# A change to a kernel

A Trainium2 kernel in Tile. Each change is traced through the code before it is run; then its result is given, and at the end why.

## The inputs

From the reference program:

~~~python
D_MODEL = 1024
BATCH = 1
SEQ = 256
DEPTH = 1
RET_HEADS = 4
RET_DV = D_MODEL // RET_HEADS
RET_DK = RET_DV // 2
RET_CHUNK = 128
SC_WIDTH = D_MODEL
CONV_WIDTH = 3
NSA_DH = 64
NSA_HEADS = D_MODEL // NSA_DH
NSA_KV_HEADS = 4
NSA_HPG = NSA_HEADS // NSA_KV_HEADS
CMP_BLOCK = 32
CMP_STRIDE = 16
CMP_HIDDEN = 256
SLC_BLOCK = 64
N_SELECT = 16
WINDOW = 512
Q_CHUNK = 64
D_FF = ((8 * D_MODEL // 3 + 127) // 128) * 128
N_BRANCH = 3
EPS = 1e-6
NEG = -1e30
FORCE = 1e6
RET_QK_W = RET_HEADS * RET_DK
RET_V_W = RET_HEADS * RET_DV
NSA_Q_W = NSA_HEADS * NSA_DH
NSA_KV_W = NSA_KV_HEADS * NSA_DH
IN_SPLITS = (RET_QK_W, RET_QK_W, RET_V_W, RET_V_W, SC_WIDTH, SC_WIDTH, SC_WIDTH,
             NSA_Q_W, 6 * NSA_KV_W, 3 * NSA_HEADS, N_BRANCH * D_MODEL)
IN_WIDTH = sum(IN_SPLITS)
IN_OFFSETS = tuple(np.cumsum(IN_SPLITS)[:-1].tolist())
kernel_name = 'hybrid_retention_shortconv_nsa_block'
_drawn_inputs = setup_inputs
def setup_inputs(seed: int = 0) -> dict:
    key = jax.random.key(seed)
    ks = jax.random.split(key, 17)
    nrm = jax.random.normal
    f32 = jnp.float32
    return {
        'x': nrm(ks[0], (BATCH, SEQ, D_MODEL), f32),
        'attn_norm_w': 1.0 + 0.02 * nrm(ks[1], (DEPTH, D_MODEL), f32),
        'w_in': nrm(ks[2], (DEPTH, D_MODEL, IN_WIDTH), f32) * D_MODEL ** -0.5,
        'ret_norm_w': 1.0 + 0.02 * nrm(ks[3], (DEPTH, RET_V_W), f32),
        'w_ret_out': nrm(ks[4], (DEPTH, RET_V_W, D_MODEL), f32) * RET_V_W ** -0.5,
        'sc_conv_w': nrm(ks[5], (DEPTH, CONV_WIDTH, SC_WIDTH), f32) * CONV_WIDTH ** -0.5,
        'w_sc_out': nrm(ks[6], (DEPTH, SC_WIDTH, D_MODEL), f32) * SC_WIDTH ** -0.5,
        'nsa_cmp_pos': 0.02 * nrm(ks[7], (DEPTH, 2, CMP_BLOCK, NSA_DH), f32),
        'nsa_cmp_w1': nrm(ks[8], (DEPTH, 2, CMP_BLOCK * NSA_DH, CMP_HIDDEN), f32) * (CMP_BLOCK * NSA_DH) ** -0.5,
        'nsa_cmp_w2': nrm(ks[9], (DEPTH, 2, CMP_HIDDEN, NSA_DH), f32) * CMP_HIDDEN ** -0.5,
        'w_nsa_out': nrm(ks[10], (DEPTH, NSA_Q_W, D_MODEL), f32) * NSA_Q_W ** -0.5,
        'w_mix_out': nrm(ks[11], (DEPTH, D_MODEL, D_MODEL), f32) * D_MODEL ** -0.5,
        'ffn_norm_w': 1.0 + 0.02 * nrm(ks[12], (DEPTH, D_MODEL), f32),
        'w_ffn_up': nrm(ks[13], (DEPTH, D_MODEL, 2 * D_FF), f32) * D_MODEL ** -0.5,
        'ffn_conv_w': nrm(ks[14], (DEPTH, CONV_WIDTH, 2 * D_FF), f32) * CONV_WIDTH ** -0.5,
        'w_ffn_down': nrm(ks[15], (DEPTH, D_FF, D_MODEL), f32) * D_FF ** -0.5,
        'final_norm_w': 1.0 + 0.02 * nrm(ks[16], (D_MODEL,), f32),
    }
def setup_inputs(seed=0):
    import zlib
    import numpy as np
    out = dict(_drawn_inputs(seed))
    spreads = {}
    factors = {'ret_norm_w': 8.0, 'nsa_cmp_pos': 39.574, 'ffn_norm_w': 4.457, 'final_norm_w': 8.161}
    for name, (base, spread) in spreads.items():
        noise = np.random.default_rng([zlib.crc32(name.encode()), seed]).standard_normal(out[name].shape)
        drawn = base * np.exp(spread * noise) if base else spread * noise
        out[name] = __import__('jax').numpy.asarray(drawn.astype(out[name].dtype))
    for name, factor in factors.items():
        out[name] = (out[name] * factor).astype(out[name].dtype)
    return out
~~~

## The kernel

This version passes the check below. Parts that the changes do not touch are left out, as marked.

~~~python
import math
from contextlib import ExitStack
import numpy as np
import concourse.bass as bass
import concourse.tile as tile
from concourse import mybir
from concourse._compat import with_exitstack
from concourse.masks import make_identity
F32 = mybir.dt.float32
F32R = mybir.dt.float32r
AF = mybir.ActivationFunctionType
OP = mybir.AluOpType
AX = mybir.AxisListType
PSUM = bass.MemoryType.PSUM
S = 256
D = 1024
KB = 8
NEG = -1e30
BIG = 3.0e38
EPS = 1e-6
NF = 22
RQ, RK, RV, RG = 0, 512, 1024, 2048
SB, SC, SX, NQ = 3072, 4096, 5120, 6144
KC, VC, KS, VS, KW, VW = 7168, 7424, 7680, 7936, 8192, 8448
NG, MG = 8704, 8752
CV_SC, CV_FC, CV_POS, CV_W2K, CV_W2V = 0, 24, 156, 188, 444
CV_N = 572
CM_Z, CM_T, CM_C0, CM_C1, CM_ANY, CM_BLK, CM_SEL = 0, 128, 384, 400, 416, 418, 422
CM_N = 486
HD = 64
# ... lines 31 to 43 left out
_ORDER = _schedule()
_INDEX = {k: i for i, k in enumerate(_ORDER)}
@with_exitstack
def kernel_body(
# ... lines 48 to 56 left out
    fin: bass.AP,
    cm: bass.AP,
    rc: bass.AP,
    out: bass.AP,
):
    nc = tc.nc
    V, A, T, G = nc.vector, nc.scalar, nc.tensor, nc.gpsimd
    def f32(ap):
        return ap.bitcast(F32)
    def pool(name, **kw):
        return tc.tile_pool(name=name, bufs=1, reuse_waits="tile", **kw)
    keep = ctx.enter_context(pool("keep"))
    wpool = ctx.enter_context(pool("wpool"))
    psum = ctx.enter_context(tc.tile_pool(name="psum", bufs=1, space=PSUM))
    mix_es = ctx.enter_context(ExitStack())
    def bank(tag):
        t = psum.tile([128, 512], F32, tag=tag, name=f"ps_{tag}", bufs=3 if tag == "mm" else 5)
        return t
    ident = keep.tile([128, 128], F32, name="ident")
    cvt = keep.tile([128, CV_N], F32, name="cvt")
    cmt = keep.tile([128, CM_N], F32, name="cmt")
    mhalf = keep.tile([128, 2], F32, name="mhalf")
    rethalf = keep.tile([128, 8], F32, name="rethalf")
    RAWB, SPB = 4, 5
    WARM = 8
    SIDE = 16
    def ring(p, nb, room=0):
        def get(o):
            o = min(o, room)
            return [p.tile([128, 1024 + room], F32R, tag=n, name=n, bufs=nb)[:, o : o + 1024] for n in ("whi", "wlo")]
        return [get] * nb
    splitters, count = ring(wpool, SPB, 4 * SIDE), [0]
    def raw_ring(n):
        return [wpool.tile([128, 1024], F32, tag="raw", name="raw", bufs=RAWB) for _ in range(n)]
    raws, loads = [raw_ring, raw_ring], [0]
    class Item:
        def __init__(self, srcs, consume, pull=0, side=0):
            self.srcs, self.consume, self.pull, self.side = srcs, consume, pull, side
            self.raw, self.parts = [], []
        def load(self):
            for (ap, n), r in zip(self.srcs, raws[loads[0] % len(raws)](len(self.srcs))):
                nc.sync.dma_start(r[:, :n], ap)
                self.raw.append(r)
            loads[0] += 1
        def split(self):
            for (ap, n), r in zip(self.srcs, self.raw):
                hi, lo = splitters[count[0] % len(splitters)](self.side)
                count[0] += 1
                A.copy(hi[:, :n], r[:, :n])
                V.tensor_sub(lo[:, :n], r[:, :n], f32(hi[:, :n]))
                self.parts.append((hi, lo))
    def halves(name, i):
        w = wp[_INDEX[(name, i)]]
        return [(w[:, 0:1024], 1024), (w[:, 1024:2048], 1024)]
    def then(it, f, before=False):
        old = it.consume
        def go(parts):
            if before:
                f()
            old(parts)
            if not before:
                f()
        it.consume = go
        return it
    def piece(name, i, consume, **kw):
        return Item(halves(name, i), consume, **kw)
    def mm(o, l, r, start, stop):
        return T.matmul(o, l, r, start=start, stop=stop, skip_group_check=True)
    def mm3(o, l, r, start, stop):
        (lh, ll), (rh, rl) = l, r
        mm(o, lh, rh, start, False)
        mm(o, lh, rl, False, False)
        mm(o, ll, rh, False, stop)
    pending = []
    def later(f):
        pending.append(f)
    def wait_pieces(n, f):
        later(f if n == 1 else lambda: wait_pieces(n - 1, f))
    def stream(items, gen=None, nxt=(), la=2, ls=1):
        n = len(items)
        items = items + list(nxt)
        for i in range(-la, n):
            if 0 <= i + la < len(items):
                for it in items[max(i, 0) : i + la + 1]:
                    if not it.raw:
                        it.load()
            if 0 <= i + ls < len(items) and not items[i + ls].parts:
                items[i + ls].split()
            if i < 0:
                continue
            due = pending[:]
            pending.clear()
            items[i].consume(items[i].parts)
            for f in due:
                f()
            for _ in range(items[i].pull):
                if gen is not None:
                    next(gen, None)
    WIDE = 288
    def f_consume(act, evac, enter=False):
        def go(parts):
            ah, al = act() if callable(act) else act
            ps = bank("mm")
            for b in range(2):
                hi, lo = parts[b]
                for k in range(KB):
                    c = slice(k * 128, (k + 1) * 128)
                    o = ps[:, b * 256 : (b + 1) * 256]
                    if enter and b == k == 0:
                        mm(ps[:, 0:WIDE], hi[:, c], ah.rearrange("p k t -> p (k t)")[:, 0:WIDE], True, False)
                    else:
                        mm(o, hi[:, c], ah[:, k, :], k == 0, False)
                    mm(o, hi[:, c], al[:, k, :], False, False)
                    mm(o, lo[:, c], ah[:, k, :], False, k == KB - 1)
            evac(ps)
        return go
    def t_pair(name, i0, act, evac, tag="mm", mid=None, **kw):
        st = {}
        def go(half):
            def run(parts):
                ah, al = act() if callable(act) else act
                for t in range(2):
                    if half == 0:
                        st[t] = bank(tag)
                    for q, (hi, lo) in enumerate(parts):
                        for kk in range(2):
                            k = half * 4 + q * 2 + kk
                            c = slice(kk * 512, (kk + 1) * 512)
                            a = slice(t * 128, (t + 1) * 128)
                            mm3(st[t], (ah[:, k, a], al[:, k, a]), (hi[:, c], lo[:, c]), k == 0, k == KB - 1)
                    if half == 1:
                        evac(t, st[t])
                    if half == 1 and t == 0 and mid is not None:
                        mid()
            return run
        return [piece(name, i0, go(0), **kw), piece(name, i0 + 1, go(1), **kw)]
    yp = mix_es.enter_context(pool("yp"))
    def shifted(tag, name, o):
        t = yp.tile([128, KB * S + 4 * SIDE], F32R, tag=tag, name=name)
        return t[:, o : o + KB * S].rearrange("p (k t) -> p k t", k=KB)
    hT = [shifted(n, n, 0) for n in ("hTh", "hTl")]
    M = []
    rstd = yp.tile([128, S], F32, name="rstd")
    ones = yp.tile([128, 128], F32, name="ones")
    x_s = yp.tile([128, HD + KB * S], F32, tag="ysch", name="xT_s")
    xT_s = x_s[:, HD:].rearrange("p (k t) -> p k t", k=KB)
    attn_w = x_s[:, 0:KB]
    xw = [yp.tile([128, KB, S], F32R, tag=n, name=n) for n in ("ynsah", "ynsal")]
    sq = yp.tile([128, KB, S], F32, tag="yscl", name="sq")
    nc.scalar.dma_start(x_s[:, 0 : HD + S], xh)
    V.memset(ones, 1.0)
    V.memset(mhalf, -0.5)
    yp.tile([128, 48], F32, name="line")
    warm = yp.tile([128, 2], F32, name="warm")
    A.activation(warm, mhalf, AF.Exp)
    pw = bank("aux")
    for _ in range(WARM):
        mm(pw[:, 0:128], ones, ones, True, True)
    make_identity(nc, ident)
    def attw(k):
        return attn_w[:, k : k + 1]
    def head_load(k0, k1):
        nc.sync.dma_start(xT_s[:, k0:k1, :], xT[:, k0:k1, :])
    def head_chunk(k0, k1):
        for k in range(k0, k1):
            A.activation(xw[0][:, k, :], xT_s[:, k, :], AF.Copy, scale=attw(k))
            V.scalar_tensor_tensor(
                xw[1][:, k, :], xT_s[:, k, :], attw(k), f32(xw[0][:, k, :]), op0=OP.mult, op1=OP.subtract
            )
    def head_square(c):
        cs = slice(2 * c, 2 * c + 2)
        A.activation(sq[:, cs, :], xT_s[:, cs, :], AF.Square)
        G.tensor_add(sq[:, 2 * c, :], sq[:, 2 * c, :], sq[:, 2 * c + 1, :])
        if c:
            G.tensor_add(sq[:, 0, :], sq[:, 0, :], sq[:, 2 * c, :])
    def row_rstd(ps, rs):
        V.tensor_scalar(rs, ps, 1.0 / D, EPS, op0=OP.mult, op1=OP.add)
        G.tensor_tensor(rs, rs, mhalf, op=OP.pow)
    def spread(rs, tmp, dst):
        pb = bank("aux")
        for t in range(2):
            c = slice(t * 128, (t + 1) * 128)
            V.tensor_scalar(tmp[:, c], ident, rs[:, t : t + 1], None, op0=OP.mult)
            tc.keep_in_program_order(mm(pb[:, c], ones, tmp[:, c], True, True))
        V.tensor_copy(dst, pb[:, 0:S])
    rs0 = yp.tile([128, 2], F32, name="rs0")
    def head_rstd():
        ps = bank("aux")
        for t in range(2):
            tc.keep_in_program_order(
                mm(ps[:, t : t + 1], sq[:, 0, t * 128 : (t + 1) * 128], ones[:, 0:1], True, True)
            )
        row_rstd(ps[:, 0:2], rs0)
    def head_spread():
        spread(rs0, sq[:, 1, :], rstd)
    def head_h(half):
        for c in range(2 * half, 2 * half + 2):
            x2k = xT_s[:, 2 * c : 2 * c + 2, :]
            G.tensor_tensor(x2k, x2k, rstd.unsqueeze(1).to_broadcast([128, 2, S]), op=OP.mult)
            for k in (2 * c, 2 * c + 1):
                A.activation(hT[0][:, k, :], xT_s[:, k, :], AF.Copy, scale=attw(k))
                V.scalar_tensor_tensor(
                    hT[1][:, k, :], xT_s[:, k, :], attw(k), f32(hT[0][:, k, :]), op0=OP.mult, op1=OP.subtract
                )
    att_es = ExitStack()
    at = att_es.enter_context(pool("at"))
    kd = [at.tile([128, 4, 528], F32R, name=n) for n in ("kdh", "kdl")]
    vz = at.tile([128, 2, 2, 4, 128], F32R, name="vz")
    vbd = at.tile([128, 4, 4, 128], F32R, name="vbd")
    sg = at.tile([128, 2, 48], F32, name="sg")
    KCOL = {("ks", 1): 0, ("ks", 0): 128, ("kw", 0): 272, ("kw", 1): 400}
# ... lines 268 to 270 left out
    def w_m(o):
        z = yp.tile([128, 2, 1024 + 4 * SIDE], F32R, tag="m", name="w_m")
        return z[:, 0, o : o + 1024], z[:, 1, o : o + 1024]
    splitters.append(w_m)
    blk = {}
    def cmp_raw_evac(kv):
        def evac(ps):
            p4 = ps.rearrange("p (b t) -> p b t", b=2)
            d = cp.tile([128, 4, S], F32, tag="dd", name="dd", bufs=2)
            dv = d.rearrange("p (b two) t -> p b two t", two=2)
            for par in range(2):
                r = slice(par * 64, par * 64 + 64)
                V.tensor_tensor(dv[0:64, :, par, :], p4[r], rstd[r].unsqueeze(1).to_broadcast([64, 2, S]), op=OP.mult)
            nc.scalar.dma_start(d[64:128, :, 0 : S - 1], d[0:64, :, 1:S])
            wait_pieces(4 if kv else 2, lambda: cmp_blocks(kv, d))
        return evac
    def cmp_blocks(kv, d):
        bb = cp.tile([128, 2048 + 4 * SIDE], F32R, tag="bb", name="bb", bufs=2)[:, 40 : 40 + 2048]
        bb = bb.rearrange("p (l s g c) -> p l s g c", l=16, s=2, g=4)
        G.memset(f32(bb), 0.0)
        pos = cvt[:, CV_POS + 16 * kv : CV_POS + 16 * kv + 16]
        tc.keep_in_program_order(A.copy(bb[:, :, 0, 0, 15], pos))
        tc.keep_in_program_order(V.tensor_sub(bb[:, :, 1, 0, 15], pos, f32(bb[:, :, 0, 0, 15])))
        d5 = d.rearrange("p g (c l two) -> p l g c two", two=2, l=8)
        for i in range(2):
            src = d5[:, :, :, i : i + 15, 0]
            hi, lo = (bb[:, 8 * i : 8 * i + 8, x, :, 0:15] for x in range(2))
            tc.keep_in_program_order(A.copy(hi, src))
            tc.keep_in_program_order(V.tensor_sub(lo, src, f32(hi)))
        blk[kv] = bb.rearrange("p l s g c -> p l (s g c)")
    def key_evac(name):
        def evac(ps):
            p4 = ps.rearrange("p (b t) -> p b t", b=2)
            kv4 = [k.rearrange("p (b two) t -> p b two t", two=2) for k in kd]
            job = []
            for par in range(2):
                r = slice(par * 64, par * 64 + 64)
                for t in range(2):
                    c = KCOL[(name, t)]
                    job.append((p4[r, :, t * 128 : (t + 1) * 128], [k[r, :, par, c : c + 128] for k in kv4]))
            for src, dst in job:
                A.copy(dst[0], src)
            for src, dst in job:
                V.tensor_sub(dst[1], src, f32(dst[0]))
            for par in range(2):
                r = slice(par * 64, par * 64 + 64)
                o = slice(64 - par * 64, 128 - par * 64)
                c = min(KCOL[(name, t)] for t in range(2))
                for k in kv4:
                    nc.gpsimd.dma_start(k[o, :, par, c : c + 256], k[r, :, par, c : c + 256])
        return evac
    hid = {}
    def w1_consume(kv, half):
        def go(parts):
            if half == 0:
                hid[kv] = bank("aux")
            ps = hid[kv][:, 0:256]
            for q, (hi, lo) in enumerate(parts):
                for l in range(4):
                    lp = half * 8 + q * 4 + l
                    c = slice(l * 256, (l + 1) * 256)
                    mm(ps, blk[kv][:, lp, :], hi[:, c], lp == 0, False)
                    mm(ps, blk[kv][:, lp, :], lo[:, c], False, lp == 15)
            if half == 1:
                compress_act(kv, ps)
        return go
    cq = {}
    def compress_tiles():
        lo = yp.tile([128, 2048], F32, tag="ynsal", name="cq_lo")
        hi = yp.tile([128, 2048], F32, tag="ynsah", name="cq_hi")
        for kv in range(2):
            cq["zr", kv] = lo[:, 256 * kv : 256 * kv + 256]
            cq["s1", kv] = lo[0:64, 512 + 256 * kv : 768 + 256 * kv]
            cq["ht", kv] = lo[:, 1024 + 128 * kv : 1152 + 128 * kv].rearrange("p (n c) -> p n c", n=2)
        cq["hr"] = hi[:, 0:1024].rearrange("p (n g o c) -> p n g o c", n=2, g=4, o=8)
        cq["vf"] = hi[:, 1024:2048].rearrange("p (g q d) -> p g q d", g=4, q=4)
    done = set()
    def compress_act(kv, ps):
        if not cq:
            compress_tiles()
        zr = cq["zr", kv]
        A.copy(zr, ps)
        later(lambda: compress_gelu(kv, zr))
    def compress_gelu(kv, zr):
        a = math.sqrt(2.0 / math.pi)
        pz = bank("aux")
# ... lines 357 to 360 left out
        V.tensor_scalar(s1, s1, 0.044715, 1.0, op0=OP.mult, op1=OP.add)
        V.tensor_mul(s1, s1, z)
        A.activation(s1, s1, AF.Tanh, scale=a)
        V.scalar_tensor_tensor(s1, s1, 1.0, z, op0=OP.add, op1=OP.mult)
        if kv == 0:
            later(lambda: later(lambda: compress_out(kv, s1)))
        else:
            later(lambda: compress_out(kv, s1))
    def compress_out(kv, th):
        pt = bank("aux")
        for n in range(2):
# ... lines 372 to 382 left out
    def compress_k(ht):
        pk = bank("aux")
        for n in range(2):
            w = cvt[:, CV_W2K + 128 * n : CV_W2K + 128 * n + 128]
            mm(pk[:, 0:64], w, ht[:, n, :], n == 0, n == 1)
        pkv = pk[:, 0:64].rearrange("p (g c) -> p g c", g=4)
        A.copy(kd[0][:, :, 256:272], pkv)
        V.tensor_sub(kd[1][:, :, 256:272], pkv, f32(kd[0][:, :, 256:272]))
        done.add("k")
# ... lines 392 to 405 left out
    def vv_evac(t, br, ps):
        rs = rs0[:, t : t + 1]
        pv = ps[:, 0:256].rearrange("p (g d) -> p g d", g=4)
        hi, lo = vz[:, t, br, :, 0:64], vz[:, t, br, :, 64:128]
        A.activation(hi, pv, AF.Copy, scale=rs)
        V.scalar_tensor_tensor(lo, pv, rs, f32(hi), op0=OP.mult, op1=OP.subtract)
    def vv_items():
        st = {}
        def go(ks, off):
            def run(parts):
                if ks[0] == 0:
                    st["a"] = [bank("aux"), bank("aux")]
                    st["w"] = bank("aux")
                for k in ks:
                    hi, lo = parts[k - off]
                    for t in range(2):
                        a = slice(t * 128, (t + 1) * 128)
                        l = (xw[0][:, k, a], xw[1][:, k, a])
                        mm3(st["a"][t][:, 0:304], l, (hi[:, 0:304], lo[:, 0:304]), k == 0, k == 7)
                        mm3(
                            st["w"][:, t * 256 : t * 256 + 256],
                            l,
                            (hi[:, 304:560], lo[:, 304:560]),
                            k == 0 and t == 0,
                            k == 7,
                        )
                        if (k, t) == (6, 0):
                            head_rest()
                        if (k, t) == (7, 0):
                            head_spread()
                if ks[-1] == 7:
                    for t in range(2):
                        vv_evac(t, 0, st["a"][t])
                        A.activation(sg[:, t, :], st["a"][t][:, 256:304], AF.Tanh, scale=rsh[:, t : t + 1])
                        V.tensor_scalar(sg[:, t, :], sg[:, t, :], 1.0, 0.5, op0=OP.add, op1=OP.mult)
                    for t in range(2):
                        vv_evac(t, 1, st["w"][:, t * 256 : t * 256 + 256])
                    cg = sg[:, 0, :].rearrange("p (h b) -> p h b", b=3)[:, :, 0:1]
                    V.tensor_scalar(cg, cg, cmt[:, CM_ANY : CM_ANY + 1], None, op0=OP.mult)
            return run
        res = []
        for ks in ([0], [1], [2, 3], [4, 5], [6, 7]):
            res.append(Item([(wv[:, j, :], 560) for j in ks], go(ks, ks[0])))
        return res
    ynsa = []
    aw_es = ExitStack()
    qs_t = {}
    sc_prod = {}
    def q_evac(g):
        def evac(ps):
            p4 = ps.rearrange("p (b t) -> p b t", b=2)
            qs = at.tile([128, 2, 2, S], F32R, tag="qs", name="qs", bufs=2)
            rows = [slice(0, 64), slice(64, 128)]
            for par in range(2):
                r = rows[par]
                A.mul(qs[r, par], p4[r], 0.125)
            for par in range(2):
                r, o = rows[par], rows[1 - par]
                V.scalar_tensor_tensor(qs[o, par], p4[r], 0.125, f32(qs[r, par]), op0=OP.mult, op1=OP.subtract)
            qs_t[g] = qs
        return evac
    def soft_step(u, t, pr):
# ... lines 468 to 471 left out
        p = aw.tile([128, 528 if t else 272], F32, tag=f"P{t}", name=f"P{t}", bufs=4)
        st = aw.tile([128, 3], F32, tag="st", name="st", bufs=6)
        sm = aw.tile([128, 3], F32, tag="sm", name="sm", bufs=6)
# ... lines 475 to 515 left out
    JOBS = [
# ... lines 517 to 520 left out
    def pt_step(u, j):
        pt = bank("aux")
        for br, pr, t, c, dst in JOBS[j]:
            T.transpose(pt[:, dst : dst + 128], u["P"][(t, pr)][:, c : c + 128], ident)
        ph = aw.tile([128, 512], F32R, tag="ph", name="ph", bufs=2)
        pl = aw.tile([128, 512], F32R, tag="pl", name="pl", bufs=2)
        A.copy(ph, pt)
        V.tensor_sub(pl, pt, f32(ph))
        u[j] = (ph, pl)
# ... lines 530 to 544 left out
    def pc_step(u):
        if u["pcT"] is None:
            return
        pt = bank("aux")
        for t in range(2):
            T.transpose(pt[:, t * 128 : (t + 1) * 128], u["pc"][:, t, :], ident)
        ch = u["pcT"]
        A.copy(ch, pt[:, 0:S])
        V.tensor_sub(ch[64:128], pt[64:128, 0:S], f32(ch[64:128]))
    def out_step(u):
        assert "v" in done
        if not ynsa:
            ynsa.extend(yp.tile([128, KB, S], F32R, tag=n, name=n) for n in ("ynsah", "ynsal"))
# ... lines 558 to 561 left out
        low = aw.tile([64, 2, S], F32, tag="low", name="low", bufs=1)
# ... lines 563 to 568 left out
    def attention():
        units = []
        for g in range(4):
            for par in range(2):
                units.append({"g": g, "par": par, "P": {}})
        cur = {}
        for i in range(len(units) + 1):
            u = units[i] if i < len(units) else None
            v = units[i - 1] if i else None
            if u is not None:
                if u["par"] == 0:
                    cur["pc"] = aw.tile([128, 2, 128], F32, tag="pc", name="pc", bufs=2)
                    V.memset(cur["pc"], 0.0)
                    cur["y"] = aw.tile([128, 2, S], F32, tag="y", name="y", bufs=2)
                u["y"] = cur["y"]
                u["pc"] = cur["pc"]
            for k in range(4):
                if u is not None:
                    soft_step(u, k // 2, k % 2)
                if v is not None:
                    if k < 3:
                        pt_step(v, k)
                    if k == 0:
                        v["pcT"] = aw.tile([128, S], F32R, tag="ch", name="ch", bufs=2)
                        pc_step(v)
                    if k:
                        av_step(v, k - 1)
                    if k == 3:
                        out_step(v)
                yield
    def conv3(z, w, o):
        A.activation(o, z, AF.Copy, scale=w[2])
        V.scalar_tensor_tensor(o[:, 1:S], z[:, 0 : S - 1], w[1], o[:, 1:S], op0=OP.mult, op1=OP.add)
        V.scalar_tensor_tensor(o[:, 2:S], z[:, 0 : S - 2], w[0], o[:, 2:S], op0=OP.mult, op1=OP.add)
    def scx_evac(j):
        def evac(ps):
            sx = sc_tmp.tile([128, S], F32, tag="sx", name="sx", bufs=1)
            A.copy(sx, ps[:, S : 2 * S])
            V.tensor_mul(sx, ps[:, 0:S], sx)
            u = sc_tmp.tile([128, S], F32, tag="u", name="u", bufs=4)
            conv3(sx, [cvt[:, CV_SC + 8 * i + j : CV_SC + 8 * i + j + 1] for i in range(3)], u)
            sc_prod[j] = u
        return evac
    def sb_evac(i):
        def evac(ps):
            for b in range(2):
                j = 2 * i + b
                u = sc_prod[j]
                V.tensor_mul(u, ps[:, b * S : (b + 1) * S], u)
                A.copy(ysc[0][:, j, :], u)
                V.tensor_sub(ysc[1][:, j, :], u, f32(ysc[0][:, j, :]))
        return evac
    rsh = at.tile([128, 2], F32, name="rsh")
    def scx(j, **kw):
        return piece("scx", j, f_consume(hT, scx_evac(j), enter=True), side=SIDE, **kw)
    def sbp(j, **kw):
        return piece("sb", j, f_consume(hT, sb_evac(j), enter=True), side=SIDE, **kw)
    def nqp(g, **kw):
        return piece("nq", g, f_consume(hT, q_evac(g), enter=True), side=SIDE, **kw)
    def head_rest():
        head_rstd()
        V.tensor_scalar(rsh, rs0, 0.5, None, op0=OP.mult)
    thg = {}
    def mg_evac(n, c):
        def evac(t, ps):
            th = yp.tile([128, 512], F32, tag="thg", name="thg", bufs=4)
            A.activation(th, ps, AF.Tanh, scale=0.5)
            thg[n, c, t] = th
        return evac
    def o_evac(n, c):
        def evac(t, ps):
            th = thg[n, c, t]
            if not M:
                M.append(yp.tile([128, 2, D], F32, tag="m", name="m"))
            d = M[0][:, t, c * 512 : (c + 1) * 512]
            if n == "o_sc":
                V.scalar_tensor_tensor(d, th, 1.0, ps, op0=OP.add, op1=OP.mult)
                return
            V.scalar_tensor_tensor(th, th, 1.0, ps, op0=OP.add, op1=OP.mult)
            V.tensor_add(d, d, th)
            if n == "o_ret":
                later(lambda: m_out(t, c))
        return evac
    def flip(src, t, c):
        pt = bank("mm")
        for b in range(4):
            T.transpose(pt[:, b * 128 : (b + 1) * 128], src[:, c * 512 + b * 128 : c * 512 + (b + 1) * 128], ident)
        return pt.rearrange("p (b t) -> p b t", b=4)
    def m_out(t, c):
        p3 = flip(M[0][:, t, :], t, c)
        hi, lo = (z[:, 4 * c : 4 * c + 4, t * 128 : (t + 1) * 128] for z in mT)
        A.mul(hi, p3, 0.5)
        V.scalar_tensor_tensor(lo, p3, 0.5, f32(hi), op0=OP.mult, op1=OP.subtract)
    GATE = {"o_ret": 0, "o_sc": 1, "o_nsa": 2}
    YY = {}
    def gate(n, **kw):
        return [p for c in range(2) for p in t_pair("mg", GATE[n] * 4 + 2 * c, hT, mg_evac(n, c), **kw)]
    def proj(n, **kw):
        return [p for c in range(2) for p in t_pair(n, 2 * c, lambda: YY[n], o_evac(n, c), **kw)]
    vv = vv_items()
    g_sc = gate("o_sc")
    items = vv + [
        then(piece("kc", 0, f_consume(xw, cmp_raw_evac(0), enter=True), side=SIDE), lambda: head_h(0), before=True),
        then(piece("vc", 0, f_consume(xw, cmp_raw_evac(1)), side=SIDE), lambda: head_h(1), before=True),
        piece("ks", 0, f_consume(hT, key_evac("ks")), side=SIDE),
        piece("kw", 0, f_consume(hT, key_evac("kw")), side=SIDE),
        g_sc[0],
        g_sc[1],
        piece("w1", 0, w1_consume(0, 0)),
        g_sc[2],
        g_sc[3],
        piece("w1", 1, w1_consume(0, 1)),
        nqp(0),
        nqp(1),
        piece("w1", 2, w1_consume(1, 0)),
        scx(0),
        scx(1),
        piece("w1", 3, w1_consume(1, 1)),
    ]
    vv[0].load()
    head_load(1, 2)
    vv[1].load()
    head_load(2, 4)
    vv[2].load()
    head_load(4, 6)
    head_load(6, 8)
    head_chunk(0, 1)
    vv[0].split()
    head_chunk(1, 2)
    vv[1].split()
    head_chunk(2, 4)
    vv[2].split()
    vv[3].load()
    nc.sync.dma_start(cvt, cv)
    nc.sync.dma_start(cmt, cm)
    for c in range(4):
        if c > 1:
            head_chunk(2 * c, 2 * c + 2)
        head_square(c)
    V.tensor_scalar(rethalf, x_s[:, KB : 2 * KB], 0.5, None, op0=OP.mult)
    att = attention()
    late = []
    plan = "x4 b0 x2 x3 q2 x6 b1 x5 x7 b2 q3 b3 s0 s1 n0 n1 s2 s3 n2 n3".split()
    p_sc, g_nsa = proj("o_sc"), gate("o_nsa")
    made = {"x": scx, "b": sbp, "q": nqp, "s": lambda j: p_sc[j], "n": lambda j: g_nsa[j]}
    for n, e in enumerate(plan):
        late.append(made[e[0]](int(e[1])))
        late[-1].pull = (36 * (n + 1)) // len(plan) - 36 * n // len(plan)
    cut = 9
    stream(items[:cut], nxt=items[cut:])
    def wide(tag):
        def get(n):
            z = yp.tile([128, 2, 1024], F32, tag=tag, name="raw_w")
            return [z[:, 0, :], z[:, 1, :]]
        return get
    raws += [wide("ysch"), wide("yscl")]
    stream(items[cut:-3], nxt=items[-3:], la=4)
    del raws[2:]
    stream(items[-3:], nxt=late[:2])
    ysc = [yp.tile([128, KB, S], F32R, tag=n, name=n) for n in ("ysch", "yscl")]
    YY.update(o_sc=ysc)
    splitters.pop()
    cp_es.close()
    aw = aw_es.enter_context(pool("aw"))
    stream(late, att)
    for _ in att:
        pass
    assert not pending
    YY.update(o_nsa=ynsa)
    aw_es.close()
# ... lines 739 to 741 left out
    yret = [bp.tile([128, KB, S], F32R, tag=n, name=n) for n in ("yreth", "yretl")]
# ... lines 743 to 745 left out
    rct = rp.tile([128, 1536], F32, name="rct")
    nc.scalar.dma_start(rct, rc)
    qk = {n: [rp.tile([128, 4, S], F32R, name=f"{n}{x}") for x in "hl"] for n in ("q", "k")}
    rv = [rp.tile([128, 2, D], F32R, name=f"rv{x}") for x in "hl"]
    gg = {(t, c): rp.tile([128, 512], F32, name=f"gg{t}{c}") for t in range(2) for c in range(2)}
    def rope_evac(n, i):
        def evac(ps):
            p3 = ps.rearrange("p (h t) -> p h t", h=2)
            C = rct[:, 0:S].unsqueeze(1)
            Sn = rct[:, S : 2 * S].unsqueeze(1)
            t1 = rp.tile([128, 2, S], F32, tag="t1", name="t1", bufs=2)
            t2 = rp.tile([128, 2, S], F32, tag="t2", name="t2", bufs=1)
            V.tensor_tensor(t1, p3, C.to_broadcast([128, 2, S]), op=OP.mult)
            for a in range(2):
                o, r = slice(64 * a, 64 * a + 64), slice(64 - 64 * a, 128 - 64 * a)
                V.tensor_tensor(t2[o], p3[r], Sn[o].to_broadcast([64, 2, S]), op=OP.mult)
            V.tensor_add(t1, t1, t2)
            hi, lo = (z[:, 2 * i : 2 * i + 2, :] for z in qk[n])
            A.copy(hi, t1)
            V.tensor_sub(lo, t1, f32(hi))
        return evac
    def rv_evac(c):
        def evac(t, ps):
            hi, lo = (z[:, t, c * 512 : (c + 1) * 512] for z in rv)
            A.copy(hi, ps)
            V.tensor_sub(lo, ps, f32(hi))
        return evac
    def rg_evac(c):
        def evac(t, ps):
            g = gg[(t, c)]
            A.activation(g, ps, AF.Tanh, scale=0.5)
            V.scalar_tensor_tensor(g, g, 1.0, ps, op0=OP.add, op1=OP.mult)
        return evac
    def ret_scores(u):
        h = u["h"]
        (qh, ql), (kh, kl) = [[z[:, h, :] for z in qk[n]] for n in ("q", "k")]
        ps = bank("aux")
# ... lines 783 to 787 left out
        s = rp.tile([128, 384], F32, tag="s", name="s", bufs=1)
        sh = rp.tile([128, 384], F32R, tag="sh", name="sh", bufs=2)
        sl = rp.tile([128, 384], F32R, tag="sl", name="sl", bufs=2)
# ... lines 791 to 796 left out
    def ret_values(u):
# ... lines 798 to 806 left out
        bs = rp.tile([128, 2, 6], F32, tag="bs", name="bs", bufs=2)
        mv = rp.tile([128, 2, 2], F32, tag="mv", name="mv", bufs=2)
        rs = rp.tile([128, 2], F32, tag="rs2", name="rs2", bufs=2)
# ... lines 810 to 833 left out
    def retention():
        us = [{"h": h} for h in range(4)]
        for i in range(6):
            if i < 4:
                ret_scores(us[i])
            if 1 <= i < 5:
                ret_values(us[i - 1])
            if i >= 2:
                ret_out(us[i - 2])
            yield
    items = [piece("r" + n, i, f_consume(hT, rope_evac(n, i), enter=(n, i) == ("q", 0)), side=SIDE) for n in "qk" for i in range(2)]
# ... lines 845 to 852 left out
    for _ in ret:
# ... lines 854 to 858 left out
    mT = [yp.tile([128, KB, S], F32R, tag=n, name="mT") for n in ("ysch", "yscl")]
    x2T = mp.tile([128, KB, S], F32, name="x2T")
    mp.tile([128, 32], F32, name="line")
    x2w = [yp.tile([128, KB, S], F32R, tag=n, name="x2w") for n in ("ynsah", "ynsal")]
    x2, hn, ffb = [], [], []
    ssq = {}
    def half_stat(t, c, dump):
        cc = slice(c * 512, c * 512 + 512)
        q = mp.tile([128, 2], F32, tag=f"ssq{c}", name="ssq", bufs=2)
        A.activation(dump, x2[t][:, cc], AF.Square, accum_out=q[:, 0:1])
        if c == 0:
            V.tensor_scalar(q[:, 1:2], q[:, 0:1], 1.0 / D, EPS, op0=OP.mult, op1=OP.add)
            ssq[t] = q
        else:
            V.scalar_tensor_tensor(q[:, 1:2], q[:, 0:1], 1.0 / D, ssq[t][:, 1:2], op0=OP.mult, op1=OP.add)
            rs = mp.tile([128, 1], F32, tag="rs", name="rs", bufs=2)
            G.tensor_tensor(rs, q[:, 1:2], mhalf[:, 0:1], op=OP.pow)
            ssq[t] = rs
    def token_room():
        x2b = bp.tile([128, 2, D], F32, tag="yreth", name="x2b")
        hnb = bp.tile([128, 2, D], F32, tag="yretl", name="hnb")
        x2.extend(x2b[:, t, :] for t in range(2))
        hn.extend(hnb[:, t, :] for t in range(2))
        nc.scalar.dma_start(x2b, xt)
    def norm_row():
        ffb.append(yp.tile([128, D], F32, tag="m", name="ffb"))
        nc.scalar.dma_start(ffb[0], ffw.to_broadcast([128, D]))
    def mix_evac(c):
        def evac(t, ps):
            cc = slice(c * 512, (c + 1) * 512)
            V.tensor_add(x2[t][:, cc], ps, x2[t][:, cc])
            V.tensor_mul(hn[t][:, cc], x2[t][:, cc], ffb[0][:, cc])
            half_stat(t, c, ps)
            if (c, t) == (1, 1):
                x2_out(0, 1)
                later(lambda: x2_out(1, 1))
        return evac
    def x2_out(t, c):
        p3 = flip(hn[t], t, c)
        hi, lo, keep_ = (z[:, 4 * c : 4 * c + 4, t * 128 : (t + 1) * 128] for z in (*x2w, x2T))
        A.copy(hi, p3)
        V.tensor_sub(lo, p3, f32(hi))
        A.copy(keep_, p3)
    def x2_first():
        for t in range(2):
            x2_out(t, 0)
    def mix_sums():
        for t in range(2):
            V.tensor_copy(rs0[:, t : t + 1], ssq[t])
        spread(rs0, ones_tmp, rstd)
    items = []
# ... lines 910 to 918 left out
    ones_tmp = fp.tile([128, 2, S], F32, tag="hf", name="hf", bufs=1).rearrange("p b t -> p (b t)")
    finb = fp.tile([128, D], F32, name="finb")
    nc.scalar.dma_start(finb, fin.to_broadcast([128, D]))
    NX = 4
    def ffn_h():
        h2.extend(shifted(n, "h2", 0) for n in ("hTh", "hTl"))
        for c in range(4):
            hf = fp.tile([128, 2, S], F32, tag="hf", name="hf", bufs=1)
            ks = slice(2 * c, 2 * c + 2)
            V.tensor_tensor(hf, x2T[:, ks, :], rstd.unsqueeze(1).to_broadcast([128, 2, S]), op=OP.mult)
            A.copy(h2[0][:, ks, :], hf)
            V.tensor_sub(h2[1][:, ks, :], hf, f32(h2[0][:, ks, :]))
    acts = {}
    def up_evac(j):
        def evac(ps):
            if j == 0:
                mix_sums()
            if j % 2 == 0:
                acts[j // 2] = [fp.tile([128, 2, S], F32R, tag=f"act{x}", name=f"act{x}", bufs=3) for x in "hl"]
            u = fp.tile([128, 2, S], F32, tag="uu", name="uu", bufs=3)
            if j < NX:
                z = fp.tile([128, 2, S], F32, tag="zz", name="zz", bufs=1)
                zf = z.rearrange("p b t -> p (b t)")
                V.tensor_tensor(z, ps.rearrange("p (b t) -> p b t", b=2), rstd.unsqueeze(1).to_broadcast([128, 2, S]), op=OP.mult)
                ps = zf
            for b in range(2):
                ch = j + NF * b
                conv3(
                    ps[:, b * S : (b + 1) * S],
                    [cvt[:, CV_FC + 44 * i + ch : CV_FC + 44 * i + ch + 1] for i in range(3)],
                    u[:, b, :],
                )
            A.activation(u[:, 0, :], u[:, 0, :], AF.Silu)
            V.tensor_mul(u[:, 0, :], u[:, 0, :], u[:, 1, :])
            hi, lo = (z[:, j % 2, :] for z in acts[j // 2])
            A.copy(hi, u[:, 0, :])
            V.tensor_sub(lo, u[:, 0, :], f32(hi))
# ... lines 956 to 958 left out
        def go(parts):
            ah, al = acts[i]
            last = i == NF // 2 - 1
            for t in range(2):
                a = slice(t * 128, (t + 1) * 128)
                for c in range(2):
                    if i == 0:
                        pd[(t, c)] = bank("aux")
                    split = i >= SPLIT and (t, c) == (1, 1)
                    if i == SPLIT and split:
                        pd["end"] = bank("aux")
                    for c0, c1 in [(0, 256), (256, 512)] if split else [(0, 512)]:
                        w = slice(c * 512 + c0, c * 512 + c1)
                        o = pd["end"][:, 0:256] if c0 else pd[(t, c)][:, 0:c1]
                        for kk, (hi, lo) in enumerate(parts):
                            start = kk == 0 and i == (SPLIT if c0 else 0)
                            mm3(o, (ah[:, kk, a], al[:, kk, a]), (hi[:, w], lo[:, w]), start, last and kk == 1)
                        if last:
                            row_done(t, w, o)
        return go
    def add_x2(t):
        for c in range(2 - t):
            ps = pd[(t, c)]
            V.tensor_add(ps, ps, x2[t][:, c * 512 : c * 512 + 512])
    def add_end():
        a, b, ps = x2[1][:, 512:768], x2[1][:, 768:1024], pd[(1, 1)]
        V.tensor_add(ps[:, 0:256], ps[:, 0:256], a)
        V.tensor_add(b, ps[:, 256:512], b)
        V.tensor_add(pd["end"][:, 0:256], pd["end"][:, 0:256], b)
    acc = {}
    pin = tc.keep_in_program_order
    def row_done(t, w, o):
        q = mp.tile([128, 2], F32, tag=f"q{w.start}", name="q", bufs=2)
# ... lines 992 to 999 left out
        if w.stop == D:
            rs = mp.tile([128, 1], F32, tag="rs", name="rs", bufs=2)
# ... lines 1002 to 1005 left out
            if t == 1:
# ... lines 1007 to 1009 left out
                scale(V, 1, slice(320, 640))
    def scale(e, t, w):
        if e is V:
            pin(V.tensor_scalar(hn[t][:, w], x2[t][:, w], ssq[t], None, op0=OP.mult))
            nc.sync.dma_start(out[:, t, w], hn[t][:, w])
        else:
            pin(A.activation(hn[t][:, w], x2[t][:, w], AF.Copy, scale=ssq[t]))
            nc.scalar.dma_start(out[:, t, w], hn[t][:, w])
    early = {}
    def up_early(j):
        def part(j, k0):
            parts, ps = early[j]
            for k in range(k0, k0 + 4):
                for b in range(2):
                    hi, lo = parts[b]
                    c = slice(k * 128, (k + 1) * 128)
                    o = ps[:, b * S : (b + 1) * S]
                    mm3(o, (hi[:, c], lo[:, c]), (x2w[0][:, k, :], x2w[1][:, k, :]), k == 0 and b == 0, k == KB - 1)
        def go(parts):
            early[j] = (parts, bank("mm"))
            if j == 0:
                mm(early[j][1][:, 0:16], parts[0][0][:, 0:128], x2w[0][:, 0, 0:16], True, True)
            part(j, 0)
            if j == 1:
                for i in range(2):
                    part(i, 4)
                    up_evac(i)(early[i][1])
# ... lines 1037 to 1052 left out
def _consts():
    p = np.arange(128)
    cm = np.zeros((128, CM_N), np.float32)
# ... lines 1056 to 1069 left out
    ang = (pos[None, :] * np.tile(theta, 2).astype(np.float32)[:, None]).astype(np.float32)
# ... lines 1071 to 1077 left out
def _pack(w):
    w_in = w["w_in"][0]
    def fm(src, *cols):
        b = np.stack([src[:, c : c + 128].reshape(KB, 128, 128) for c in cols])
        return b.transpose(2, 0, 1, 3).reshape(128, 2048)
    def tm(src, col, half):
        return src[half * 512 : half * 512 + 512, col : col + 512].reshape(4, 128, 512).transpose(1, 0, 2).reshape(128, 2048)
    single = {"kc": KC, "vc": VC, "ks": KS, "kw": KW}
# ... lines 1086 to 1088 left out
    w1 = w["nsa_cmp_w1"][0].reshape(2, 2, 8, 128, 256)
# ... lines 1090 to 1111 left out
    def pk(v):
        return v.reshape(-1, 128).T
# ... lines 1114 to 1117 left out
    cv = np.concatenate(
        [
            pk(w["sc_conv_w"][0]),
            pk(w["ffn_conv_w"][0]),
            pos,
            w2k,
# ... lines 1124 to 1129 left out
    cm, rc = _consts()
# ... lines 1131 to 1134 left out
def kernel(**inputs):
# ... lines 1136 to 1141 left out
    for name, a in _pack({k: np.asarray(v) for k, v in inputs.items()}).items():
        a = np.ascontiguousarray(a)
        arrays[f"in_{name}_dram"] = a
        args.append(nc.dram_tensor(f"in_{name}_dram", a.shape, _mybir.dt.from_np(a.dtype), kind="ExternalInput").ap())
    args.append(nc.dram_tensor("out_0_dram", (128, 2, D), F32, kind="ExternalOutput").ap())
# ... lines 1147 to 1152 left out
~~~

## The check

Each version is built for the chip and then run in the instruction-level simulator with its race detector on. The run must end, and the outputs must be finite and agree with the reference within bounds. A version can fail by a data race, a semaphore race, a deadlock, NaN or inf, wrong values, a read of memory that it has not written, or a refusal by the build. The simulator fills memory that was never written with NaN and refuses most reads of bytes that still belong to an earlier tile. Tile gives a tile its slot at its first write; tiles of one tag take their slots in the order in which the code first writes them, while other ready work may be reordered; a deadlock over slots is found when the kernel is built.

## Change 1, to the kernel above

~~~diff
--- before.py
+++ after.py
@@ -78,7 +78,7 @@
     mhalf = keep.tile([128, 2], F32, name="mhalf")
     rethalf = keep.tile([128, 8], F32, name="rethalf")
     RAWB, SPB = 4, 5
-    WARM = 8
+    WARM = 10
     SIDE = 16
     def ring(p, nb, room=0):
         def get(o):
@@ -89,20 +89,26 @@
     def raw_ring(n):
         return [wpool.tile([128, 1024], F32, tag="raw", name="raw", bufs=RAWB) for _ in range(n)]
     raws, loads = [raw_ring, raw_ring], [0]
+    exact = [False]
+    def in_order(ins):
+        if exact[0]:
+            tc.keep_in_program_order(ins)
     class Item:
         def __init__(self, srcs, consume, pull=0, side=0):
             self.srcs, self.consume, self.pull, self.side = srcs, consume, pull, side
+            self.room = None
             self.raw, self.parts = [], []
         def load(self):
-            for (ap, n), r in zip(self.srcs, raws[loads[0] % len(raws)](len(self.srcs))):
+            room = self.room or raws[loads[0] % len(raws)]
+            for (ap, n), r in zip(self.srcs, room(len(self.srcs))):
                 nc.sync.dma_start(r[:, :n], ap)
                 self.raw.append(r)
             loads[0] += 1
-        def split(self):
+        def split(self, cast=A.copy):
             for (ap, n), r in zip(self.srcs, self.raw):
                 hi, lo = splitters[count[0] % len(splitters)](self.side)
                 count[0] += 1
-                A.copy(hi[:, :n], r[:, :n])
+                in_order(cast(hi[:, :n], r[:, :n]))
                 V.tensor_sub(lo[:, :n], r[:, :n], f32(hi[:, :n]))
                 self.parts.append((hi, lo))
     def halves(name, i):
@@ -219,13 +225,13 @@
         nc.sync.dma_start(xT_s[:, k0:k1, :], xT[:, k0:k1, :])
     def head_chunk(k0, k1):
         for k in range(k0, k1):
-            A.activation(xw[0][:, k, :], xT_s[:, k, :], AF.Copy, scale=attw(k))
+            in_order(A.activation(xw[0][:, k, :], xT_s[:, k, :], AF.Copy, scale=attw(k)))
             V.scalar_tensor_tensor(
                 xw[1][:, k, :], xT_s[:, k, :], attw(k), f32(xw[0][:, k, :]), op0=OP.mult, op1=OP.subtract
             )
     def head_square(c):
         cs = slice(2 * c, 2 * c + 2)
-        A.activation(sq[:, cs, :], xT_s[:, cs, :], AF.Square)
+        in_order(A.activation(sq[:, cs, :], xT_s[:, cs, :], AF.Square))
         G.tensor_add(sq[:, 2 * c, :], sq[:, 2 * c, :], sq[:, 2 * c + 1, :])
         if c:
             G.tensor_add(sq[:, 0, :], sq[:, 0, :], sq[:, 2 * c, :])
@@ -249,8 +255,8 @@
         row_rstd(ps[:, 0:2], rs0)
     def head_spread():
         spread(rs0, sq[:, 1, :], rstd)
-    def head_h(half):
-        for c in range(2 * half, 2 * half + 2):
+    def head_h(c):
+        if True:
             x2k = xT_s[:, 2 * c : 2 * c + 2, :]
             G.tensor_tensor(x2k, x2k, rstd.unsqueeze(1).to_broadcast([128, 2, S]), op=OP.mult)
             for k in (2 * c, 2 * c + 1):
@@ -260,7 +266,12 @@
                 )
     att_es = ExitStack()
     at = att_es.enter_context(pool("at"))
-    kd = [at.tile([128, 4, 528], F32R, name=n) for n in ("kdh", "kdl")]
+    kd = []
+    def key_room(tag):
+        z = at.tile([128, 2, 1056], F32, tag=tag, name="raw_k")
+        return lambda n: [z[:, i, 0:1024] for i in range(n)]
+    def query_room(n):
+        return [at.tile([128, 1024], F32, tag="qs", name="raw_q", bufs=2) for _ in range(n)]
     vz = at.tile([128, 2, 2, 4, 128], F32R, name="vz")
     vbd = at.tile([128, 4, 4, 128], F32R, name="vbd")
     sg = at.tile([128, 2, 48], F32, name="sg")
@@ -273,8 +284,10 @@
         return z[:, 0, o : o + 1024], z[:, 1, o : o + 1024]
     splitters.append(w_m)
     blk = {}
-    def cmp_raw_evac(kv):
+    def cmp_raw_evac(kv, first=None):
         def evac(ps):
+            if first:
+                first()
             p4 = ps.rearrange("p (b t) -> p b t", b=2)
             d = cp.tile([128, 4, S], F32, tag="dd", name="dd", bufs=2)
             dv = d.rearrange("p (b two) t -> p b two t", two=2)
@@ -300,6 +313,8 @@
         blk[kv] = bb.rearrange("p l s g c -> p l (s g c)")
     def key_evac(name):
         def evac(ps):
+            if not kd:
+                kd.extend(at.tile([128, 4, 528], F32R, tag=n, name=n) for n in ("kdh", "kdl"))
             p4 = ps.rearrange("p (b t) -> p b t", b=2)
             kv4 = [k.rearrange("p (b two) t -> p b two t", two=2) for k in kd]
             job = []
@@ -429,24 +444,24 @@
                             k == 0 and t == 0,
                             k == 7,
                         )
-                        if (k, t) == (6, 0):
-                            head_rest()
-                        if (k, t) == (7, 0):
-                            head_spread()
                 if ks[-1] == 7:
+                    head_rest()
+                    items[6].split()
                     for t in range(2):
+                        A.activation(sg[:, t, :], st["a"][t][:, 256:304], AF.Tanh, scale=rsh[:, t : t + 1])
                         vv_evac(t, 0, st["a"][t])
-                        A.activation(sg[:, t, :], st["a"][t][:, 256:304], AF.Tanh, scale=rsh[:, t : t + 1])
-                        V.tensor_scalar(sg[:, t, :], sg[:, t, :], 1.0, 0.5, op0=OP.add, op1=OP.mult)
                     for t in range(2):
                         vv_evac(t, 1, st["w"][:, t * 256 : t * 256 + 256])
-                    cg = sg[:, 0, :].rearrange("p (h b) -> p h b", b=3)[:, :, 0:1]
-                    V.tensor_scalar(cg, cg, cmt[:, CM_ANY : CM_ANY + 1], None, op0=OP.mult)
             return run
         res = []
         for ks in ([0], [1], [2, 3], [4, 5], [6, 7]):
             res.append(Item([(wv[:, j, :], 560) for j in ks], go(ks, ks[0])))
         return res
+    def nsa_gates():
+        for t in range(2):
+            A.activation(sg[:, t, :], sg[:, t, :], AF.Copy, scale=0.5, bias=0.5)
+        cg = sg[:, 0, :].rearrange("p (h b) -> p h b", b=3)[:, :, 0:1]
+        A.activation(cg, cg, AF.Copy, scale=cmt[:, CM_ANY : CM_ANY + 1])
     ynsa = []
     aw_es = ExitStack()
     qs_t = {}
@@ -629,10 +644,10 @@
         head_rstd()
         V.tensor_scalar(rsh, rs0, 0.5, None, op0=OP.mult)
     thg = {}
-    def mg_evac(n, c):
+    def mg_evac(n, c, early):
         def evac(t, ps):
             th = yp.tile([128, 512], F32, tag="thg", name="thg", bufs=4)
-            A.activation(th, ps, AF.Tanh, scale=0.5)
+            A.activation(th, ps, AF.Tanh, scale=rsh[:, t : t + 1] if early else 0.5)
             thg[n, c, t] = th
         return evac
     def o_evac(n, c):
@@ -661,22 +676,20 @@
         V.scalar_tensor_tensor(lo, p3, 0.5, f32(hi), op0=OP.mult, op1=OP.subtract)
     GATE = {"o_ret": 0, "o_sc": 1, "o_nsa": 2}
     YY = {}
-    def gate(n, **kw):
-        return [p for c in range(2) for p in t_pair("mg", GATE[n] * 4 + 2 * c, hT, mg_evac(n, c), **kw)]
+    def gate(n, early=False, **kw):
+        act = xw if early else hT
+        return [p for c in range(2) for p in t_pair("mg", GATE[n] * 4 + 2 * c, act, mg_evac(n, c, early), **kw)]
     def proj(n, **kw):
         return [p for c in range(2) for p in t_pair(n, 2 * c, lambda: YY[n], o_evac(n, c), **kw)]
     vv = vv_items()
-    g_sc = gate("o_sc")
+    g_sc = gate("o_sc", early=True)
     items = vv + [
-        then(piece("kc", 0, f_consume(xw, cmp_raw_evac(0), enter=True), side=SIDE), lambda: head_h(0), before=True),
-        then(piece("vc", 0, f_consume(xw, cmp_raw_evac(1)), side=SIDE), lambda: head_h(1), before=True),
-        piece("ks", 0, f_consume(hT, key_evac("ks")), side=SIDE),
+        piece("kc", 0, f_consume(xw, cmp_raw_evac(0, head_spread), enter=True), side=SIDE),
+        piece("vc", 0, f_consume(xw, cmp_raw_evac(1), enter=True), side=SIDE),
+        *[then(g_sc[c], lambda c=c: head_h(c), before=True) for c in range(4)],
+        piece("w1", 0, w1_consume(0, 0)),
+        piece("ks", 0, f_consume(hT, key_evac("ks"), enter=True), side=SIDE),
         piece("kw", 0, f_consume(hT, key_evac("kw")), side=SIDE),
-        g_sc[0],
-        g_sc[1],
-        piece("w1", 0, w1_consume(0, 0)),
-        g_sc[2],
-        g_sc[3],
         piece("w1", 1, w1_consume(0, 1)),
         nqp(0),
         nqp(1),
@@ -685,27 +698,37 @@
         scx(1),
         piece("w1", 3, w1_consume(1, 1)),
     ]
+    kc, vc = items[5:7]
+    vv[3].room, vv[4].room, vc.room = key_room("kdh"), key_room("kdl"), query_room
     vv[0].load()
     head_load(1, 2)
     vv[1].load()
     head_load(2, 4)
     vv[2].load()
     head_load(4, 6)
+    vv[3].load()
     head_load(6, 8)
+    vv[4].load()
+    kc.load()
+    vc.load()
+    nc.sync.dma_start(cmt, cm)
+    nc.sync.dma_start(cvt, cv)
+    exact[0] = True
     head_chunk(0, 1)
-    vv[0].split()
+    vv[0].split(V.tensor_copy)
     head_chunk(1, 2)
     vv[1].split()
     head_chunk(2, 4)
     vv[2].split()
-    vv[3].load()
-    nc.sync.dma_start(cvt, cv)
-    nc.sync.dma_start(cmt, cm)
+    head_chunk(4, 6)
+    vv[3].split()
+    head_chunk(6, 8)
+    vv[4].split()
     for c in range(4):
-        if c > 1:
-            head_chunk(2 * c, 2 * c + 2)
         head_square(c)
-    V.tensor_scalar(rethalf, x_s[:, KB : 2 * KB], 0.5, None, op0=OP.mult)
+    exact[0] = False
+    then(vc, lambda: V.tensor_scalar(rethalf, x_s[:, KB : 2 * KB], 0.5, None, op0=OP.mult))
+    then(vc, nsa_gates)
     att = attention()
     late = []
     plan = "x4 b0 x2 x3 q2 x6 b1 x5 x7 b2 q3 b3 s0 s1 n0 n1 s2 s3 n2 n3".split()
@@ -714,7 +737,7 @@
     for n, e in enumerate(plan):
         late.append(made[e[0]](int(e[1])))
         late[-1].pull = (36 * (n + 1)) // len(plan) - 36 * n // len(plan)
-    cut = 9
+    cut = 11
     stream(items[:cut], nxt=items[cut:])
     def wide(tag):
         def get(n):
~~~

### Trace

1. Hunks in order.
- `WARM` 8→10: two more matmuls into `pw` (aux).
- `in_order`, `Item.room`, `split(cast)`: pins casts, lets a load land in another tag.
- `head_chunk` and `head_square`: ACT ops pinned.
- `head_h(c)`: one chunk pair per call.
- `kd` made lazily; `key_room` on tags kdh/kdl, `query_room` on tag qs.
- `cmp_raw_evac(first)`: `head_spread` moves into the kc evacuation.
- `key_evac` creates `kd`.
- vv: `head_rest` and `items[6].split()` follow k=7; the gate affine moves to `nsa_gates` (ACT).
- `mg_evac` and `gate(early)`: the o_sc gate uses `xw`, scale `rsh`.
- Item order: 0-4 vv, 5 kc, 6 vc, 7-10 g_sc, 11 w1.0, 12 ks, 13 kw, 14 w1.1; still 21 items.
- Preamble: seven loads and five splits ahead of the stream; `rethalf` after vc; `cut` 11.

2. Do the early splits deadlock on whi/wlo (bufs 5)? `splitters` has six entries; counts 5, 11, 17 go to `w_m` (tag m, one slot).
- vv0 takes count 0, vv1 1, vv2 2-3, vv3 4 and 5 (`w_m`), vv4 6-7.
- Counts 6-7 are the sixth and seventh whi tiles and need the vv0 and vv1 tiles released, which their matmuls do.
- Those matmuls need `xw` chunks 0 and 1, their own hi/lo and three aux banks. Every `xw` write, up to `head_chunk(6, 8)`, precedes `vv[4].split()` in the code, so nothing they need sits behind the blocked cast.
- kc (counts 8-9) needs vv2 consumed. vc (10, 11) needs both vv3 parts consumed, and those matmuls are traced before `items[6].split()`.
- g_sc0 (12-13) needs vv4 consumed.
Every wait points to matmuls of an earlier item, so there is no cycle.

3. Raw ring, 4 slots. vv0, vv1 and vv2 fill 1+1+2. vv3, vv4 and vc use their own rooms. `kc.load()` needs the vv0 and vv1 raws freed by their splits. Those splits sit behind `head_chunk(0,1)` and `head_chunk(1,2)`, fed by `xh` and by `head_load(1, 2)`, issued before `kc.load()`. g_sc0 loads at i=5 into vv2's slots. g_sc1 loads at i=6 into kc's slots, split at i=4. The ring turns over cleanly.

4. Second stream. By the end of the first stream items 0..12 are loaded, so `loads` = 13. Items 13..20 take `raws[1,2,3,0,1,2,3,0]`.
- ysch goes to items 14 and 18. The last readers of `x_s` are `head_h(3)` at item 10 and `rethalf` at item 6.
- yscl goes to items 15 and 19. The last use of `sq` is `head_spread` at item 5.
- Item 14 is split at local i=2 and item 18 is loaded at i=3; 15 and 19 run one trip later.
- Ring items 13, 16, 17, 20 reuse the slots of 11, 12, 13, 16, each split before the load.
Each slot is free in program order when asked for.

5. Tags kdh/kdl. `raw_k` is 2×1056×4 = 8448 B and `kd` is 4×528×4 = 8448 B. `raw_q` is 4096 B, `qs` is 2×2×256×4 = 4096 B, both with bufs=2. The pool does not grow. The splits read `r[:, :560]` and `r[:, :1024]`, exactly what the DMA wrote.
Could `kd` expose bytes of `raw_k`? `key_evac("ks")` writes columns 0:256 and `("kw")` 272:528, rows `r` by engine and rows `o` by DMA, for both `par`. `compress_k` writes 256:272 and runs after item 14, when `kd` has existed since item 12. All 528 columns are written under the new name. `qs[r, par]` and `qs[o, par]` cover that tile fully. Lines 268-270, `soft_step` and `av_step` are left out.

6. Statistics chain. `head_square` 0..3 finish in the preamble. `head_rest` at item 4 writes `rs0` and `rsh` before `scale=rsh[:, t : t + 1]` and `vv_evac`. The pinned Squares follow vv4's casts on ACT, which step 2 shows complete. `first()` runs `head_spread` at the top of the kc evacuation, so `rstd` is written before `rstd[r]` is read there and in vc. `head_h(0..3)` at items 7-10 scale `xT_s` in place after `head_chunk` and the Squares have read it, and fill `hT` k=0..7 before its first reader, ks at item 12.

7. PSUM. Aux tiles in order of first write: `pw`, `a0`, `w`, `a1`, the `head_rstd` bank, which is five of five; `pb` reuses the released `pw`. The mm tag (3 slots): kc, vc, then two gate banks, the second waiting only on the kc evacuation. That evacuation needs `pb`, an aux bank. `hid[0]` holds one aux bank over items 11-14 while ks and kw use mm. Slots suffice.

8. `enter=True` on vc and ks. The first matmul starts on columns 0:288, reading k=0 and 32 columns of k=1 of a fully written `xw` or `hT`. The Trainium skill, "PSUM — Partial Sum Buffer", states that a start matmul clears the written-bits of its whole bank, not the data. The b=1, k=0 matmul starts again after the b=0 group has ended, overwriting 256:512 and the stray 256:288 with it. Columns 0:256 keep the finished sum.

9. Early gate values. In `t_pair` the stationary operand is `ah[:, k, a]`, so output partitions are the tokens of block t. `xw` = x·attn_w and `rsh[:, t]` = 0.5·rstd per token. tanh(rsh·ps) equals the former tanh(0.5·(hT product)). `xw` (ynsah/ynsal) is last read at item 10; `compress_tiles` takes those tags at item 14. `thg` holds four tiles in four slots until o_sc frees them in `late`, ahead of the o_nsa gate evacuations that need them.

10. `cmp_blocks` timing. `wait_pieces(2)` from i=5 fires at i=7, before `blk[0]` is read at item 11. `wait_pieces(4)` from i=6 fires at i=10, well before w1.2 at item 17. `cvt` is loaded in the preamble.

11. `nsa_gates`. The Trainium skill, "ScalarE: Activation LUTs", gives an activation as func(scale·in + bias), with immediates or per-partition pointers allowed. Copy with 0.5 and 0.5 gives 0.5·tanh + 0.5, equal to the removed (tanh+1)·0.5. The second Copy multiplies `cg` by a [128,1] SBUF column of `cmt`, loaded earlier. `sg` is written at item 4, changed after item 6 and read only in `attention`; Tile orders the in-place ACT pair. How the builder handles a bias on Copy is not printed.

12. `V.tensor_copy` as cast: SBUF fp32 into an F32R tile, four bytes each, on the engine that also writes the F32R `lo`. `lo = r − f32(hi)` recovers the remainder whatever rounding `hi` received. `items[6]` resolves to vc when it is called, and `stream` skips it at i=5 because `parts` is filled.

13. Weighing. No fault was followed to a failure. The riskiest new access is `vv[4].split()`, pinned on ACT and writing whi slots still held by vv0 and vv1. It is closed by `head_chunk(6, 8)` and all earlier splits standing before it, so the releasing matmuls can run. The smaller open point is the biased Copy in `nsa_gates`. The version is expected to pass.

Verdict before the run: it passes the check (chance of passing: 85 in 100).

### Result

The version passed the check.

## Why change 1 passed

A near version read memory that it had not written, or went out of bounds:

~~~text
RuntimeError: Attempt to read data for sbuf tensor rstd_74 (id: 13) accessed memory that's uninitialized
~~~

From that version to this one:

~~~diff
--- before.py
+++ after.py
@@ -285,6 +285,8 @@
     splitters.append(w_m)
     blk = {}
-    def cmp_raw_evac(kv):
+    def cmp_raw_evac(kv, first=None):
         def evac(ps):
+            if first:
+                first()
             p4 = ps.rearrange("p (b t) -> p b t", b=2)
             d = cp.tile([128, 4, S], F32, tag="dd", name="dd", bufs=2)
@@ -683,5 +685,5 @@
     g_sc = gate("o_sc", early=True)
     items = vv + [
-        then(piece("kc", 0, f_consume(xw, cmp_raw_evac(0), enter=True), side=SIDE), head_spread),
+        piece("kc", 0, f_consume(xw, cmp_raw_evac(0, head_spread), enter=True), side=SIDE),
         piece("vc", 0, f_consume(xw, cmp_raw_evac(1), enter=True), side=SIDE),
         *[then(g_sc[c], lambda c=c: head_h(c), before=True) for c in range(4)],
~~~

The change takes `head_spread()` out of the vv loop, where `if (k, t) == (7, 0)` wrote `rstd` before any reader. Its first writer is `V.tensor_copy(dst, pb[:, 0:S])` in `spread`. The first reader is now the kc evacuation, `V.tensor_tensor(dv[0:64, :, par, :], p4[r], rstd[r]...)`.

The rule comes from the code and the message. Tile derives dependencies from the order in which accesses are traced, so a read traced before the first write waits for nothing and meets unwritten bytes.

The passing version keeps the order with `if first: first()` at the top of `evac` and `cmp_raw_evac(0, head_spread)`. The kc matmuls are traced first, then the write of `rstd`, then its read. `rs0` is ready because `head_rest()` ran at item 4.

The near version used `then(piece("kc", ...), head_spread)`. With `before=False`, `then` calls `old(parts)` first, and that ends in `evac(ps)`, so `rstd` is read before `head_spread` writes it. The message names the tensor, `rstd_74`, as uninitialized. It does not name the instruction, which is likely that `tensor_tensor`. On a chip the read would likely scale `d` for kc by stale bytes (not run).

The trace in hindsight. Step 6 decided it: "`first()` runs `head_spread` at the top of the kc evacuation". Step 13 ranked the whi slots of `vv[4].split()` as riskiest, while the near version broke on the `rstd` order.

The recounts agree: 21 items, `loads` = 13, 8448 B and 4096 B per tile and partition, and `cmp_blocks` firing at i=7 and i=10.

Step 5 rested partly on left-out lines (`soft_step`, `av_step`), and step 11 left the bias on Copy open. The result settles that the build accepts the biased Copy and the `V.tensor_copy` cast, and that no slot cycle forms. It settles nothing about the chip.

To carry over. When a change moves the callback that first writes a tile, follow the wrapper's call order (before or after the consume, which includes the evacuation) and confirm that the write is traced ahead of the tile's first read.
